# Transformer block: gated feed-forwards, convolution, attention, layer norms, in split fp32

A Trainium2 kernel in raw Bass, and a series of changes to it. Each change is traced through the code, then its result is given.

The sync engine streams weight units of 128 by 1024 floats into four `raw` slots; the scalar engine copies each into one of eight `w_hi` slots, and the vector engine subtracts to get `w_lo`. The tensor engine forms every product with a weight as three matmuls (high by high, high by low, low by high) into `acc`, whose four PSUM banks are two pairs of row tiles. The scalar and vector engines read the finished tiles, and transposes through `tb` turn results into the next left-hand operand, again split into a high and a low part. The engines are ordered against one another by counting semaphores, among them `raw_loaded`, `hi_ready`, `lo_ready` and `unit_used` for the weights, `tile0_full` and `acc_out` for the accumulators, `tr_full`, `lhs_hi` and `lhs_lo` for the operands.

## The inputs

The reference program's inputs, by name, type and shape:

~~~text
x: float32 [1, 256, 2048]
ln1_g: float32 [1, 2048]
ln1_b: float32 [1, 2048]
ffn1_wg: float32 [1, 2048, 5632]
ffn1_wu: float32 [1, 2048, 5632]
ffn1_wd: float32 [1, 5632, 2048]
w_in: float32 [1, 2048, 12288]
conv_dw: float32 [1, 31, 1, 1024]
conv_db: float32 [1, 1024]
conv_ln_g: float32 [1, 1024]
conv_ln_b: float32 [1, 1024]
w_conv_out: float32 [1, 1024, 2048]
w_attn_out: float32 [1, 2048, 2048]
w_out: float32 [1, 2048, 2048]
ln2_g: float32 [1, 2048]
ln2_b: float32 [1, 2048]
ffn2_wg: float32 [1, 2048, 5632]
ffn2_wu: float32 [1, 2048, 5632]
ffn2_wd: float32 [1, 5632, 2048]
ln3_g: float32 [1, 2048]
ln3_b: float32 [1, 2048]
~~~

## The kernel

This version passes the check below. Parts that the changes do not touch are left out, as marked.

~~~python
from contextlib import ExitStack
import numpy as np
import concourse.bass as bass
from concourse import mybir
F32 = mybir.dt.float32
F32R = mybir.dt.float32r
ACT = mybir.ActivationFunctionType
ALU = mybir.AluOpType
AX_X = mybir.AxisListType.X
P = 128
D = 2048
T = 256
TT = T // P
FF = 5632
H = 16
DH = 128
CC = 1024
TAPS = 31
PAD = TAPS - 1
EPS = 1e-5
ALPHA = 2.0 ** 0.25
SCALE = DH ** -0.5
COLS = 512
UK = 2
UNIT = UK * COLS
RAW = 4
SPLIT = 8
GROUP = 4
KD = D // P
UD = KD // UK
KF = FF // P
UF = KF // UK
KC = CC // P
UC = KC // UK
NFF = FF // COLS
ND = D // COLS
BLK = COLS // P
HG = 4
NG = H // HG
NORM_ORDER = ((0, 0), (0, 1), (1, 0), (1, 1), (0, 2), (0, 3), (1, 2), (1, 3))
START = ((slice(0, 2), (0,)), (slice(2, 4), (1,)), (slice(4, 8), (2, 3)), (slice(8, 12), (4, 5)),
         (slice(12, 16), (6, 7)))
SC = 3 * P
class Segment:
    def __init__(self, before, n, chunks, iters):
        self.n, self.chunks, self.iters = n, chunks, iters
        if before is None:
            self.unit0, self.chunk0, self.raw0, self.split0, self.loads0 = 0, 0, 0, 0, [0] * RAW
        else:
            b = before
            self.unit0 = b.unit0 + b.n * b.iters
            self.chunk0 = b.chunk0 + b.chunks * b.iters
            self.raw0, self.split0 = (b.raw0 + b.n) % RAW, (b.split0 + b.n) % SPLIT
            self.loads0 = [x + y * b.iters for x, y in zip(b.loads0, b.loads_per_iteration())]
    def loads_per_iteration(self):
        return [sum(self.raw(j) == s for j in range(self.n)) for s in range(RAW)]
    def raw(self, j):
        return (self.raw0 + j) % RAW
    def split(self, j):
        return (self.split0 + j) % SPLIT
    def unit(self, i, j):
        return self.n * i + (self.unit0 + j)
    def loaded(self, i, j):
        s = self.raw(j)
        earlier = sum(self.raw(k) == s for k in range(j))
        return 16 * self.loads_per_iteration()[s] * i + 16 * (self.loads0[s] + earlier + 1)
    def before(self, i, j, slots):
        back = slots
        if self.n % slots and not (isinstance(i, int) and i == 0):
            back = self.n % slots if j < self.n % slots else self.n % slots + slots
            if j >= slots:
                back = slots
        v = self.unit(i, j) + 1 - back
        return None if isinstance(v, int) and v <= 0 else v
    def chunk(self, i, c):
        return self.chunks * i + (self.chunk0 + c)
# ... lines 77 to 89 left out
def build(nc, stream, xT, x, ln, conv_ln, conv_w, conv_b, consts, out):
    up1, down1, conv_in, first_q, heads, gates, attn_out, conv_out, mix_out, up2, down2 = segments()
    ctx = ExitStack()
    with ctx:
        base = -(-nc.sbuf_base // 64) * 64
        top = [base]
        def place(name, shape, dt=F32, at=None):
            size = 4 * int(np.prod(shape[1:]))
            if at is None:
                at = top[0]
                top[0] += -(-size // 32) * 32
            return nc.alloc_sbuf_tensor_at(name, shape, dt, offset=at)
# ... lines 102 to 128 left out
        def mix(name, shape, dt=F32):
            t = place(name, shape, dt, at=at[0])
            at[0] += 4 * int(np.prod(shape[1:]))
            return t
# ... lines 133 to 147 left out
        cT_hi = place("cT_hi", [P, KC, T], F32R, at=x_at)
        cT_lo = place("cT_lo", [P, KC, T], F32R, at=x_at + 4 * KC * T)
        ct = place("ct", [P, TT, CC], at=x_at + 8 * KC * T)
        cgb = place("cgb", [P, 2, CC], at=x_at + 8 * KC * T + 4 * TT * CC)
        acc = ctx.enter_context(nc.psum_tensor("acc", [P, 4, COLS], F32))
        tb = ctx.enter_context(nc.psum_tensor("tb", [P, 4, COLS], F32))
        def sem(name):
            return ctx.enter_context(nc.semaphore(name))
        raw_loaded = [sem(f"raw_loaded{s}") for s in range(RAW)]
        hi_ready = sem("hi_ready")
        lo_ready = sem("lo_ready")
        unit_used = sem("unit_used")
        tile0_full = sem("tile0_full")
        acc_out = [sem("acc_out0"), sem("acc_out1")]
        tr_full = sem("tr_full")
        lhs_hi = sem("lhs_hi")
        lhs_lo = sem("lhs_lo")
        x_loaded = [sem(f"x_loaded{q}") for q in range(len(START))]
        res_loaded = sem("res_loaded")
        ident_loaded = sem("ident_loaded")
        gb_loaded = sem("gb_loaded")
        cgb_loaded = sem("cgb_loaded")
        alibi_loaded = sem("alibi_loaded")
        cw_loaded = sem("cw_loaded")
        half_ready = sem("half_ready")
        ln_step = sem("ln_step")
        var_ready = sem("var_ready")
        rstd_ready = sem("rstd_ready")
        ln_ready = sem("ln_ready")
        ch_ready = sem("ch_ready")
        conv_step = sem("conv_step")
        qk_ready = sem("qk_ready")
        s_ready = sem("s_ready")
        smax_ready = sem("smax_ready")
        exp_ready = sem("exp_ready")
        p_ready = sem("p_ready")
        pT_ready = sem("pT_ready")
        silu_ready = sem("silu_ready")
        gated = sem("gated")
        merged = sem("merged")
        stored = sem("stored")
        u0_down1 = NFF
        u0_conv = u0_down1 + ND
        u0_q = u0_conv + 2
        u0_heads = u0_q + 1
        u1_heads = NFF + 2
        u0_gates = u0_heads + 2 * NG
        u1_attn = u1_heads + 2 * NG
        u0_convo = u0_gates + ND - 1
        u0_mix = u0_convo + ND
        u0_up2 = u0_mix + ND
        u1_up2 = u1_attn + ND
        u0_down2 = u0_up2 + NFF
        b_up1 = len(START)
        b_ln1 = b_up1 + 2 * NFF
        b_heads = b_ln1 + 8
        b_convt = b_heads + 2 * NG
        b_merge = b_convt + 4
        b_ln2 = b_merge + 2 * ND
        b_up2 = b_ln2 + 8
        t_up1 = 0
        t_ln1 = 2 * NFF
        t_conv = t_ln1 + 8
        t_heads = t_conv + 4
        TH = 2 + 2 + HG + HG + 2
        t_convo = t_heads + TH * NG
        t_convt = t_convo + 4
        t_merge = t_convt + 4
        t_ln2 = t_merge + 2 * ND
        t_up2 = t_ln2 + 8
        def f32(ap):
            return ap.bitcast(F32)
        block = ctx.enter_context(nc.Block())
        @block.sync
        def _(sp):
            def load(seg, i, j):
                v = seg.before(i, j, RAW)
                if v is not None:
                    sp.wait_ge(lo_ready, v)
                src = stream[bass.ds(seg.unit(i, j), 1)].rearrange("a p n -> p (a n)")
                sp.dma_start(raw[:, seg.raw(j)], src).then_inc(raw_loaded[seg.raw(j)], 16)
            def loads(seg, first=0):
                with sp.Fori(first, seg.iters) as i:
                    for j in range(seg.n):
                        load(seg, i, j)
            def load_once(seg):
                for j in range(seg.n):
                    load(seg, 0, j)
            def load_gb(n, dst):
                for k in range(2):
                    sp.dma_start(dst[:, k], ln[2 * n + k:2 * n + k + 1].to_broadcast([P, D])).then_inc(gb_loaded, 16)
            for q, (blocks, units) in enumerate(START):
                sp.dma_start(x_stage[:, blocks], xT[:, blocks]).then_inc(x_loaded[q], 16)
                for j in units:
                    load(up1, 0, j)
            sp.dma_start(ident[:], consts[:, 0:P]).then_inc(ident_loaded, 16)
            load(up1, 0, UD)
            sp.dma_start(res[:], x).then_inc(res_loaded, 16)
            for j in range(UD + 1, up1.n):
                load(up1, 0, j)
            loads(up1, 1)
            load_once(down1)
            loads(down1, 1)
            sp.wait_ge(unit_used, down1.unit(ND - 1, UD))
            load_gb(0, ln_gb[0])
            load_once(conv_in)
            load_once(first_q)
            sp.dma_start(alibi[:], consts[:, P:P + SC + H]).then_inc(alibi_loaded, 16)
            sp.dma_start(cw[:, 0:KC * TAPS], conv_w).then_inc(cw_loaded, 16)
            sp.dma_start(cw[:, KC * TAPS:], conv_b).then_inc(cw_loaded, 16)
            loads(heads)
            loads(gates)
            for j in range(attn_out.n):
                load(attn_out, 0, j)
            sp.wait_ge(unit_used, attn_out.unit(0, 0))
            for k in range(2):
                sp.dma_start(cgb[:, k], conv_ln[k:k + 1].to_broadcast([P, CC])).then_inc(cgb_loaded, 16)
            loads(attn_out, 1)
            load_once(conv_out)
            load_once(mix_out)
            sp.wait_ge(merged, 2 * ND)
            load_gb(1, ln_gb[1])
            loads(mix_out, 1)
            loads(up2)
            load_once(down2)
            loads(down2, 1)
            sp.wait_ge(unit_used, down2.unit(ND - 1, UD))
            load_gb(2, ln_gb[2])
            for n, (t, p) in enumerate((t, p) for t in range(TT) for p in range(ND)):
                sp.wait_ge(ln_ready, 18 + n + 1)
                cols = slice(p * COLS, (p + 1) * COLS)
                sp.dma_start(out[t * P:(t + 1) * P, cols], res[:, t, cols]).then_inc(stored, 16)
            sp.wait_ge(stored, 16 * TT * ND)
        @block.scalar
        def _(act):
            def hi(seg, i, *units):
                for j in units:
                    v = seg.before(i, j, SPLIT)
                    if v is not None:
                        act.wait_ge(unit_used, v)
                    act.wait_ge(raw_loaded[seg.raw(j)], seg.loaded(i, j))
                    act.activation(w_hi[:, seg.split(j)], raw[:, seg.raw(j)], ACT.Copy).then_inc(hi_ready, 1)
            def tile_full(seg, i, c, last, t):
                if t == 0:
                    act.wait_ge(tile0_full, seg.chunk(i, c) + 1)
                else:
                    act.wait_ge(unit_used, seg.unit(i, last) + 1)
            def block_hi(dst, bank, filled):
                act.wait_ge(tr_full, filled)
                act.activation(dst, tb[:, bank].rearrange("p (b n) -> p b n", b=BLK), ACT.Copy).then_inc(lhs_hi, 1)
            def gate(seg, i, func):
                for t in range(TT):
                    tile_full(seg, i, 0, UD - 1, t)
                    act.activation(act_sb[:, t], acc[:, t], func).then_inc(acc_out[0], 1)
            def after_norm(seg, t0):
                def piece_hi(n):
                    t, p = NORM_ORDER[n]
                    block_hi(xT_hi[:, BLK * p:BLK * (p + 1), t * P:(t + 1) * P], 2 * t + p % 2, t0 + n + 1)
# ... lines 306 to 318 left out
            def hidden_hi(i, t0):
                for t in range(TT):
                    block_hi(hT_hi[:, bass.ds(BLK * i, BLK), t * P:(t + 1) * P], t, 2 * i + (t0 + t + 1))
            def up(seg, i, t0, start):
                if start is None:
                    hi(seg, i, 0, 1, 2, 3, 4, 5, 6, 7)
                    hidden_hi(i - 1, t0)
                else:
                    start()
                hi(seg, i, 8, 9, 10, 11)
                gate(seg, i, ACT.Silu)
                hi(seg, i, 12, 13, 14, 15)
            def down(seg, t0):
                hi(seg, 0, *range(8))
                hidden_hi(NFF - 1, t0)
                hi(seg, 0, *range(8, UF))
                with act.Fori(1, ND) as i:
                    hi(seg, i, *range(UF))
            def first():
                for q, (blocks, units) in enumerate(START):
                    act.wait_ge(x_loaded[q], 16)
                    act.activation(xT_hi[:, blocks], x_stage[:, blocks], ACT.Copy).then_inc(lhs_hi, 1)
                    hi(up1, 0, *units)
            up(up1, 0, t_up1, first)
            with act.Fori(1, NFF) as i:
                up(up1, i, t_up1, None)
            down(down1, t_up1)
            def conv_block(n):
                for t in range(TT):
                    act.wait_ge(tr_full, t_conv + 2 * n + t + 1)
                    act.activation(ch[:, BLK * n:BLK * (n + 1), PAD + t * P:PAD + (t + 1) * P],
                                   tb[:, t].rearrange("p (b n) -> p b n", b=BLK), ACT.Copy).then_inc(ch_ready, 1)
            def conv_gate(c, last):
                for t in range(TT):
                    tile_full(conv_in, 0, c, last, t)
                    act.activation(act_sb[:, t], acc[:, t], ACT.Sigmoid).then_inc(acc_out[0], 1)
            after_norm(conv_in, t_ln1)
            hi(conv_in, 0, 8, 9, 10, 11)
# ... lines 357 to 364 left out
            with act.Fori(0, NG) as g:
                tg = TH * g + t_heads
                hi(heads, g, 0, 1, 2, 3)
                for t in range(TT):
                    if t == 0:
                        act.wait_ge(tile0_full, heads.chunk(g, 0))
                        act.wait_ge(tr_full, tg - TH + 4)
                    else:
                        act.wait_ge(unit_used, heads.unit(g, 0))
                    act.activation(act_sb[:, t], acc[:, t], ACT.Copy).then_inc(acc_out[0], 1)
                hi(heads, g, 4, 5, 6, 7)
                for t in range(TT):
                    act.wait_ge(tr_full, tg + (t + 1))
                    act.activation(qT[:, :, t * P:(t + 1) * P], tb[:, t].rearrange("p (b n) -> p b n", b=HG),
                                   ACT.Copy).then_inc(qk_ready, 1)
                hi(heads, g, 8, 9, 10, 11)
                for t in range(TT):
                    tile_full(heads, g, 0, UD - 1, t)
                    act.activation(act_sb[:, t], acc[:, 2 + t], ACT.Copy).then_inc(acc_out[1], 1)
                hi(heads, g, 12, 13, 14, 15)
                for t in range(TT):
                    act.wait_ge(tr_full, tg + (2 + t + 1))
                    act.activation(kT[:, :, t * P:(t + 1) * P], tb[:, 2 + t].rearrange("p (b n) -> p b n", b=HG),
                                   ACT.Copy).then_inc(qk_ready, 1)
                hi(heads, g, 16, 17, 18, 19)
                for t in range(TT):
                    tile_full(heads, g, 1, 2 * UD - 1, t)
                    act.activation(vt[:, t], acc[:, t], ACT.Copy).then_inc(acc_out[0], 1)
                hi(heads, g, 20, 21, 22, 23)
                act.wait_ge(smax_ready, 3 * g + 3)
# ... lines 395 to 400 left out
                for t in range(TT):
                    tile_full(heads, g, 2, 3 * UD - 1, t)
                    act.activation(sig[:, bass.ds(g, 1), t], acc[:, 2 + t:3 + t], ACT.Sigmoid).then_inc(acc_out[1], 1)
                hi(heads, g, 28, 29, 30, 31)
                for h in range(HG):
                    act.wait_ge(tr_full, tg + (8 + h + 1))
                    act.activation(pT[:, h], tb[:, h, 0:SC], ACT.Copy).then_inc(pT_ready, 1)
                for b in range(2):
                    act.wait_ge(tr_full, tg + (12 + b + 1))
                    act.activation(oT_hi[:, bass.ds(4 * g + 2 * b, 2)],
                                   tb[:, b].rearrange("p (h n) -> p h n", h=2), ACT.Copy).then_inc(lhs_hi, 1)
            def conv_out_gate(i):
                for t in range(TT):
                    if t == 0:
                        act.wait_ge(tile0_full, gates.chunk(i - 1, 0))
                    else:
                        act.wait_ge(unit_used, gates.unit(i - 1, 0))
                    act.activation(sig[:, bass.ds(i + (ND - 1), 1), t], acc[:, t:t + 1],
                                   ACT.Sigmoid).then_inc(acc_out[0], 1)
# ... lines 420 to 437 left out
            def merged_hi(c):
                for t in range(TT):
                    block_hi(oT_hi[:, BLK * c:BLK * (c + 1), t * P:(t + 1) * P], 2 * (c % 2) + t,
                             t_merge + 2 * c + t + 1)
# ... lines 442 to 456 left out
        def _(dve):
            steps = [0]
            pieces_done = [0]
            def lo(seg, i, *units):
                for j in units:
                    dve.wait_ge(hi_ready, seg.unit(i, j) + 1)
                    s = seg.split(j)
                    dve.tensor_tensor(w_lo[:, s], raw[:, seg.raw(j)], f32(w_hi[:, s]),
                                      ALU.subtract).then_inc(lo_ready, 1)
            def tile_full(seg, i, c, last, t):
                if t == 0:
                    dve.wait_ge(tile0_full, seg.chunk(i, c) + 1)
                else:
                    dve.wait_ge(unit_used, seg.unit(i, last) + 1)
            def block_lo(dst, hi_part, bank, done):
                dve.wait_ge(lhs_hi, done)
                dve.tensor_tensor(dst, tb[:, bank].rearrange("p (b n) -> p b n", b=BLK), f32(hi_part),
                                  ALU.subtract).then_inc(lhs_lo, 1)
            def step(ins):
                ins.then_inc(ln_step, 1)
                steps[0] += 1
                return steps[0]
            def add_rows(t, cols, seg, i, uses):
                tile_full(seg, i, 0, seg.n - 1, t)
                dve.scalar_tensor_tensor(out=res[:, t, cols], in0=res[:, t, cols], scalar=ALPHA, in1=acc[:, t],
                                         op0=ALU.mult, op1=ALU.add).then_inc(acc_out[0], 1)
            def row_stats(t, c, cols, use):
                dve.wait_ge(acc_out[0], 2 * use + t + 1)
                return dve.bn_stats(stats[:, t, c], res[:, t, cols])
            def finish_stats(t, last, groups):
                dve.wait_ge(ln_step, step(last))
                done = step(dve.bn_aggr(mv[:, t], stats[:, t, 0:groups].rearrange("p a b -> p (a b)")))
                dve.wait_ge(ln_step, done)
                dve.tensor_scalar(var_eps[:, t], mv[:, t, 1:2], EPS, None, ALU.add).then_inc(var_ready, 1)
            def norm_pieces(t, pieces, gb):
# ... lines 492 to 500 left out
                for p, mark in zip(pieces, marks):
                    cols = slice(p * COLS, (p + 1) * COLS)
                    dve.wait_ge(ln_step, mark)
                    dve.scalar_tensor_tensor(out=res[:, t, cols], in0=act_sb[:, p % 2], scalar=rstd[:, t],
                                             in1=gb[:, 1, cols], op0=ALU.mult, op1=ALU.add).then_inc(ln_ready, 1)
            last_cols = slice((ND - 1) * COLS, D)
            def norm(seg, u0, n, b0, nxt):
                gb = ln_gb[n]
                use = u0 + ND - 1
                def piece_lo(m):
                    t, p = NORM_ORDER[m]
                    blocks, rows = slice(BLK * p, BLK * (p + 1)), slice(t * P, (t + 1) * P)
                    block_lo(xT_lo[:, blocks, rows], xT_hi[:, blocks, rows], 2 * t + p % 2, b0 + m + 1)
# ... lines 514 to 540 left out
            rs = [0]
            def hidden(seg, i, last, use):
                for t in range(TT):
                    dve.wait_ge(acc_out[0], 2 * use + (t + 1))
                    tile_full(seg, i, 1, last, t)
                    dve.scalar_tensor_tensor(out=act_sb[:, t], in0=act_sb[:, t], scalar=0.5, in1=acc[:, 2 + t],
                                             op0=ALU.mult, op1=ALU.mult).then_inc(acc_out[1], 1)
            def hidden_lo(i, b0):
                for t in range(TT):
                    rows = slice(t * P, (t + 1) * P)
                    block_lo(hT_lo[:, bass.ds(BLK * i, BLK), rows], hT_hi[:, bass.ds(BLK * i, BLK), rows], t,
                              2 * i + (b0 + t + 1))
            def up(seg, u0, b0, start):
                start()
                lo(seg, 0, *range(8, 16))
                with dve.Fori(1, NFF) as i:
                    lo(seg, i, 0, 1, 2, 3)
                    hidden(seg, i - 1, 2 * UD - 1, i + (u0 - 1))
                    lo(seg, i, 4, 5, 6, 7)
                    hidden_lo(i - 1, b0)
                    lo(seg, i, *range(8, 16))
            def down(seg, before, u_up, u0, b0):
                lo(seg, 0, 0, 1, 2, 3)
                hidden(before, NFF - 1, 2 * UD - 1, u_up + NFF - 1)
                lo(seg, 0, 4, 5, 6, 7)
                hidden_lo(NFF - 1, b0)
                lo(seg, 0, *range(8, UF))
                with dve.Fori(1, ND) as i:
                    rows_before(seg, i, u0, lambda: lo(seg, i, 0, 1), lambda: lo(seg, i, 2, 3, 4))
                    lo(seg, i, *range(5, UF))
            def rows_before(seg, i, u0, ahead, between):
                cols = bass.ds(COLS * (i - 1), COLS)
                ahead()
                add_rows(0, cols, seg, i - 1, None)
                between()
                dve.wait_ge(acc_out[0], 2 * i + (2 * u0 - 1))
                dve.bn_stats(stats[:, 0, bass.ds(i - 1, 1)].rearrange("p a b -> p (a b)"), res[:, 0, cols])
                add_rows(1, cols, seg, i - 1, None)
                dve.wait_ge(acc_out[0], 2 * i + 2 * u0)
                dve.bn_stats(stats[:, 1, bass.ds(i - 1, 1)].rearrange("p a b -> p (a b)"), res[:, 1, cols])
            def first():
                for q, (blocks, units) in enumerate(START):
                    dve.wait_ge(lhs_hi, q + 1)
                    dve.tensor_tensor(xT_lo[:, blocks], x_stage[:, blocks], f32(xT_hi[:, blocks]),
                                      ALU.subtract).then_inc(lhs_lo, 1)
                    lo(up1, 0, *units)
            up(up1, 0, b_up1, first)
            dve.wait_ge(res_loaded, 16)
            down(down1, up1, 0, u0_down1, b_up1)
            norm(down1, u0_down1, 0, b_ln1, conv_in)
            def conv_value(c, last, use):
                for t in range(TT):
                    dve.wait_ge(acc_out[0], 2 * use + t + 1)
                    tile_full(conv_in, 0, c, last, t)
                    dve.tensor_tensor(act_sb[:, t], act_sb[:, t], acc[:, 2 + t], ALU.mult).then_inc(acc_out[1], 1)
            dve.memset(ch[:, :, 0:PAD], 0.0).then_inc(conv_step, 2)
            lo(conv_in, 0, *range(8, 20))
            conv_value(1, 2 * UD - 1, u0_conv)
            lo(conv_in, 0, *range(20, 32))
            lo(first_q, 0, 0, 1, 2, 3)
            conv_value(3, 4 * UD - 1, u0_conv + 1)
# ... lines 602 to 605 left out
            NT = 2 * TAPS
            with dve.Fori(0, NG) as g:
# ... lines 608 to 624 left out
                for h in range(HG):
                    dve.wait_ge(tr_full, tg + (4 + h + 1))
                    dve.scalar_tensor_tensor(out=pr[:, h], in0=alibi[:, 0:SC],
                                             scalar=alibi[:, bass.ds(HG * g + (SC + h), 1)],
                                             in1=tb[:, h, 0:SC], op0=ALU.mult, op1=ALU.add).then_inc(s_ready, 1)
                dve.wait_ge(s_ready, HG * g + HG)
                dve.tensor_reduce(smax[:, 0:HG], pr[:, :, 0:P], AX_X, ALU.max).then_inc(smax_ready, 1)
# ... lines 632 to 650 left out
                for b in range(2):
                    two = bass.ds(4 * g + 2 * b, 2)
                    dve.wait_ge(lhs_hi, 2 * g + (b_heads + b + 1))
                    dve.tensor_tensor(oT_lo[:, two], tb[:, b].rearrange("p (h n) -> p h n", h=2), f32(oT_hi[:, two]),
                                      ALU.subtract).then_inc(lhs_lo, 1)
            with dve.Fori(0, ND - 1) as i:
                lo(gates, i, *range(UD))
            def attn_rows(i):
                for t in range(TT):
                    tile_full(attn_out, i - 1, 0, UD - 1, t)
                    g = sig[:, bass.ds(i - 1, 1), t]
                    dve.tensor_tensor(g, g, acc[:, 2 + t:3 + t], ALU.mult).then_inc(acc_out[1], 1)
# ... lines 663 to 696 left out
            def merge(c):
                for t in range(TT):
                    tile_full(conv_out, 0, c, UC * (c + 1) - 1, t)
                    dve.tensor_tensor(sig[:, ND + c, t], sig[:, ND + c, t], acc[:, t], ALU.mult).then_inc(acc_out[0], 1)
                for t in range(TT):
                    dve.wait_ge(acc_out[0], 2 * (u0_convo + c) + t + 1)
                    dve.tensor_tensor(sig[:, c, t], sig[:, c, t], sig[:, ND + c, t], ALU.add).then_inc(merged, 1)
            def merged_lo(c):
                for t in range(TT):
                    blocks, rows = slice(BLK * c, BLK * (c + 1)), slice(t * P, (t + 1) * P)
                    block_lo(oT_lo[:, blocks, rows], oT_hi[:, blocks, rows], 2 * (c % 2) + t,
                              b_merge + 2 * c + t + 1)
# ... lines 709 to 732 left out
            dve.wait_ge(rstd_ready, rs[0] + 1)
            norm_pieces(0, (0, 1), ln_gb[2])
            add_rows(1, last_cols, down2, ND - 1, use)
            finish_stats(1, row_stats(1, ND - 1, last_cols, use), ND)
            norm_pieces(0, (2, 3), ln_gb[2])
            dve.wait_ge(rstd_ready, rs[0] + 2)
            norm_pieces(1, (0, 1), ln_gb[2])
            norm_pieces(1, (2, 3), ln_gb[2])
        @block.gpsimd
        def _(pool):
            nc.gpsimd.memset(minus_half[:], -0.5).then_inc(half_ready, 1)
            pool.wait_ge(half_ready, 1)
            for n in range(4 * TT):
                pool.wait_ge(var_ready, n + 1)
                nc.gpsimd.tensor_tensor(rstd[:, n % TT], var_eps[:, n % TT], minus_half[:],
                                        ALU.pow).then_inc(rstd_ready, 1)
        @block.tensor
        def _(pe):
            def product(out_ap, x, k, rows, s, b, begin, end):
                cols = slice(b * COLS, (b + 1) * COLS)
                pe.matmul(out_ap, x[0][:, k, rows], w_hi[:, s, cols], start=begin, stop=False)
                pe.matmul(out_ap, x[0][:, k, rows], w_lo[:, s, cols], start=False, stop=False)
                return pe.matmul(out_ap, x[1][:, k, rows], w_hi[:, s, cols], start=False, stop=end)
            def groups_of(n):
                size = (n - 1) % GROUP + 1
                return [range(0, size)] + [range(j, j + GROUP) for j in range(size, n, GROUP)]
            def chunk(seg, i, j0, n, pair, x, use, groups=None, after={}, ready={}):
                for units in groups or groups_of(n):
                    for t in range(TT):
                        rows = slice(t * P, (t + 1) * P)
                        if units[0] == 0:
                            v = 2 * use + (t - 1)
                            if not (isinstance(v, int) and v <= 0):
                                pe.wait_ge(acc_out[pair], v)
                        for j in units:
                            if t == 0:
                                pe.wait_ge(lo_ready, seg.unit(i, j0 + j) + 1)
                            if (j, t) in ready:
                                ready[(j, t)]()
                            for b in range(UK):
                                mm = product(acc[:, 2 * pair + t], x, UK * j + b, rows, seg.split(j0 + j), b,
                                             j == 0 and b == 0, j == n - 1 and b == UK - 1)
                            if t == 1:
                                mm.then_inc(unit_used, 1)
                            elif j == n - 1:
                                mm.then_inc(tile0_full, 1)
                            if (j, t) in after:
                                after[(j, t)]()
            def rows_out(seg, u0, x, behind_last, tail):
                g = groups_of(seg.n)
                with pe.Fori(1, ND) as i:
                    chunk(seg, i - 1, 0, seg.n, 0, x, i + (u0 - 1), groups=g[-tail:])
                    chunk(seg, i, 0, seg.n, 0, x, i + u0, groups=g[:-tail])
                chunk(seg, ND - 1, 0, seg.n, 0, x, u0 + ND - 1, groups=[range(g[-tail][0], seg.n)], after=behind_last)
            def turn(bank, blocks):
                for n, b in enumerate(blocks):
                    mm = pe.transpose(tb[:, bank, n * P:(n + 1) * P], b, ident[:])
                mm.then_inc(tr_full, 1)
            def turn_act(bank, t):
                turn(bank, [act_sb[:, t, n * P:(n + 1) * P] for n in range(BLK)])
            xT = (xT_hi, xT_lo)
            hT = (hT_hi, hT_lo)
            oT = (oT_hi, oT_lo)
            cT = (cT_hi, cT_lo)
            def wait_lhs(n):
                return lambda: pe.wait_ge(lhs_lo, n)
            def turn_hidden(i, u1, b0):
                for t in range(TT):
                    pe.wait_ge(acc_out[1], 2 * i + (2 * u1 + t + 1))
                    pe.wait_ge(lhs_lo, 2 * i + (b0 + t - 1))
                    turn_act(t, t)
            def up(seg, u0, u1, b0, after, ready):
                chunk(seg, 0, 0, UD, 0, xT, u0, after=after, ready=ready)
                chunk(seg, 0, UD, UD, 1, xT, u1)
                with pe.Fori(1, NFF) as i:
                    chunk(seg, i, 0, UD, 0, xT, i + u0, after={(3, 0): lambda: turn_hidden(i - 1, u1, b0)})
                    chunk(seg, i, UD, UD, 1, xT, i + u1)
            def down(seg, u0, u1, b0, behind_last, tail):
                chunk(seg, 0, 0, UF, 0, hT, u0, groups=groups_of(UF)[:-tail],
                      ready={(0, 0): wait_lhs(b0 + 2 * (NFF - 1))},
                      after={(groups_of(UF)[0][-1], 1): lambda: turn_hidden(NFF - 1, u1, b0)})
                pe.wait_ge(lhs_lo, b0 + 2 * NFF)
                rows_out(seg, u0, hT, behind_last, tail)
            def turn_piece(n, r0, b0):
                t, p = NORM_ORDER[n]
                pe.wait_ge(ln_ready, r0 + n + 1)
                pe.wait_ge(lhs_lo, b0 if n < 4 else b0 + n - 3)
                turn(2 * t + p % 2, [res[:, t, p * COLS + k * P:p * COLS + (k + 1) * P] for k in range(BLK)])
            def turns_before(seg, r0, b0):
                return {(seg.n - 2, 1): lambda: turn_piece(0, r0, b0), (seg.n - 1, 1): lambda: turn_piece(1, r0, b0)}
            def turns_behind(r0, b0):
                places = [(2, 0), (3, 0), (1, 1), (2, 1), (6, 0), (7, 0)]
                after = {at: (lambda n=n: turn_piece(n, r0, b0)) for n, at in enumerate(places, 2)}
                needed = [(0, 0), (2, 0), (0, 1), (2, 1), (4, 0), (6, 0), (4, 1), (6, 1)]
                return after, {at: wait_lhs(b0 + n + 1) for n, at in enumerate(needed)}
            up(up1, 0, 0, b_up1, {}, {(units[0], 0): wait_lhs(q + 1) for q, (_, units) in enumerate(START)})
            pe.wait_ge(ident_loaded, 16)
            down(down1, u0_down1, 0, b_up1, turns_before(down1, 0, b_ln1), 1)
            def turn_conv(n):
                for t in range(TT):
                    pe.wait_ge(acc_out[1], 2 * (NFF + n) + t + 1)
                    if n == 1:
                        pe.wait_ge(ch_ready, t + 1)
                    turn_act(t, t)
            after, ready = turns_behind(0, b_ln1)
            chunk(conv_in, 0, 0, UD, 0, xT, u0_conv, after=after, ready=ready)
            chunk(conv_in, 0, UD, UD, 1, xT, NFF)
            chunk(conv_in, 0, 2 * UD, UD, 0, xT, u0_conv + 1, after={(3, 0): lambda: turn_conv(0)})
            chunk(conv_in, 0, 3 * UD, UD, 1, xT, NFF + 1)
            chunk(first_q, 0, 0, UD, 0, xT, u0_q, after={(3, 0): lambda: turn_conv(1)})
            pe.wait_ge(ch_ready, 4)
            with pe.Fori(0, NG) as g:
                def turn_q():
                    for t in range(TT):
                        pe.wait_ge(acc_out[0], 2 * (2 * g) + (2 * u0_heads + t - 1))
                        pe.wait_ge(lhs_lo, 2 * g + b_heads)
                        turn_act(t, t)
                def turn_k():
                    for t in range(TT):
                        pe.wait_ge(acc_out[1], 2 * (2 * g) + (2 * u1_heads + t + 1))
                        turn_act(2 + t, t)
                def scores():
                    pe.wait_ge(qk_ready, 4 * g + 4)
                    for h in range(HG):
                        pe.matmul(tb[:, h, 0:P], qT[:, h, 0:P], kT[:, h, 0:P], start=True, stop=True)
                        pe.matmul(tb[:, h, P:SC], qT[:, h, P:T], kT[:, h, :], start=True,
                                  stop=True).then_inc(tr_full, 1)
                def turn_p():
                    pe.wait_ge(p_ready, (2 * HG + 1) * g + (2 * HG + 1))
                    for h in range(HG):
                        turn(h, [pr[:, h, n * P:(n + 1) * P] for n in range(3)])
                def outputs():
                    pe.wait_ge(pT_ready, HG * g + HG)
                    for h in range(HG):
                        o = tb[:, h // 2, (h % 2) * T:(h % 2 + 1) * T]
                        cols = slice(h * DH, (h + 1) * DH)
                        pe.matmul(o, vt[:, 0, cols], pT[:, h, 0:T], start=True, stop=False)
                        mm = pe.matmul(o[:, P:T], vt[:, 1, cols], pT[:, h, T:SC], start=False, stop=True)
                        if h % 2 == 1:
                            mm.then_inc(tr_full, 1)
                chunk(heads, g, 0, UD, 1, xT, 2 * g + u1_heads, after={(3, 0): turn_q})
                chunk(heads, g, UD, UD, 0, xT, 2 * g + u0_heads, after={(3, 0): turn_k, (7, 0): scores})
# ... lines 875 to 878 left out
            def turn_conv_out():
                pe.wait_ge(conv_step, 2 * TAPS * NG + 2)
                for t in range(TT):
                    for half in range(2):
                        turn(2 * t + half, [ch[:, BLK * half + n, PAD + t * P:PAD + (t + 1) * P] for n in range(BLK)])
            def turn_conv_rows():
                for t in range(TT):
                    pe.wait_ge(silu_ready, t + 1)
                    for half in range(2):
                        turn(2 * t + half, [ct[:, t, half * COLS + n * P:half * COLS + (n + 1) * P] for n in range(BLK)])
            chunk(attn_out, 0, 0, UD, 1, oT, u1_attn, ready={(0, 0): wait_lhs(b_convt)}, after={(3, 0): turn_conv_out})
            chunk(attn_out, 1, 0, UD, 1, oT, u1_attn + 1, after={(3, 0): turn_conv_rows})
            with pe.Fori(2, ND) as i:
                chunk(attn_out, i, 0, UD, 1, oT, i + u1_attn)
            def turn_merged(c):
                for t in range(TT):
                    pe.wait_ge(merged, 2 * c + t + 1)
                    if c >= 2:
                        pe.wait_ge(lhs_lo, b_merge + 2 * (c - 2) + t + 1)
                    turn(2 * (c % 2) + t, [sig[:, c, t, n * P:(n + 1) * P] for n in range(BLK)])
            for c in range(ND):
                chunk(conv_out, 0, c * UC, UC, 0, cT, u0_convo + c, ready={(0, 0): wait_lhs(b_merge)} if c == 0 else {},
                      after={(3, 0): lambda: turn_merged(c - 1)} if c else {})
            chunk(mix_out, 0, 0, UD, 0, oT, u0_mix, groups=groups_of(UD)[:1], ready={(0, 0): wait_lhs(b_merge + 4)},
                  after={(3, 0): lambda: turn_merged(ND - 1)})
            pe.wait_ge(lhs_lo, b_ln2)
            rows_out(mix_out, u0_mix, oT, turns_before(mix_out, 10, b_ln2), 1)
            after, ready = turns_behind(10, b_ln2)
            up(up2, u0_up2, u1_up2, b_up2, after, ready)
            down(down2, u0_down2, u1_up2, b_up2, {}, 2)
def units_of(w, col0):
    c = w[:, col0:col0 + COLS]
    return c.reshape(-1, UK, P, COLS).transpose(0, 2, 1, 3).reshape(-1, P, UNIT)
# ... lines 912 to 916 left out
    def ffn(wg, wu, wd):
        for c in range(NFF):
            parts.extend([units_of(wg, c * COLS), units_of(wu, c * COLS)])
        parts.extend(units_of(wd, c * COLS) for c in range(ND))
# ... lines 921 to 933 left out
def shape_constants():
    c = np.zeros((P, P + SC + H), np.float32)
    c[:, 0:P] = np.eye(P, dtype=np.float32)
    q = np.arange(P)[:, None]
    k = np.arange(P)[None, :]
    causal = np.where(k <= q, k - q, -1e37)
    c[:, P:P + SC] = np.concatenate([causal, k - (q + P), causal], axis=1)
    c[:, P + SC:] = [2.0 ** (-8.0 * (h + 1) / H) / SCALE for h in range(H)]
    return c
def kernel(**inputs):
# ... lines 944 to 958 left out
    args = [nc.dram_tensor(f"in_{n}", a.shape, mybir.dt.from_np(a.dtype), kind="ExternalInput").ap()
            for n, a in arrays.items()]
    out = nc.dram_tensor("out_0", (T, D), F32, kind="ExternalOutput").ap()
# ... lines 962 to 965 left out
~~~

## The check

Each version is built for the chip and then run in the instruction-level simulator with its race detector on. The run must end, and the outputs must be finite and agree with the reference within bounds. A version can fail by a data race (a PSUM bank conflict among them), a semaphore race, a deadlock, NaN or inf, wrong values, a read of memory that it has not written, or a refusal by the build. The simulator fills memory that was never written with NaN and refuses most reads of bytes that still belong to an earlier tile.

## Change 1, to the kernel above

~~~diff
--- before.py
+++ after.py
@@ -198,7 +198,7 @@
         u0_up2 = u0_mix + ND
         u1_up2 = u1_attn + ND
         u0_down2 = u0_up2 + NFF
-        b_up1 = len(START)
+        b_up1 = len(START) + UK
         b_ln1 = b_up1 + 2 * NFF
         b_heads = b_ln1 + 8
         b_convt = b_heads + 2 * NG
~~~

The change raises `b_up1` from `len(START)` to `len(START) + UK`, and with it every later base that is computed from it. Two things are to be checked: whether `lhs_hi` and `lhs_lo` are raised exactly `b_up1` times before the first hidden block, and whether the bases from `b_ln1` on keep their distances from one another.

`START` has five entries. For each, `first` on the scalar engine raises `lhs_hi` once, and `first` on the vector engine raises `lhs_lo` once, so both stand at 5 when the loops of `up` begin. `b_up1` is now 5 + 2 = 7.

On trip 1 the tensor engine reaches `turn_hidden(i - 1, u1, b0)` after unit 3 of tile 0. For t = 0 it waits for `lhs_lo` 2 · 0 + (7 + 0 - 1) = 6 before it turns anything. The sixth raise belongs to `hidden_lo(i - 1, b0)`, whose `block_lo` waits for `lhs_hi` 7 + 0 + 1 = 8. The next raise of `lhs_hi` past 5 is in `hidden_hi`, whose first copy waits for `tr_full` 1. That count is raised by the very transposes held back by `lhs_lo`. The tensor, scalar and vector engines wait on one another.

The later bases are each computed from the one before: `b_ln1` is `b_up1 + 2 * NFF`, `b_heads` is `b_ln1 + 8`, and so on. Their distances are unchanged, but all of them stand two above the raises, and the loop never gets past the first block.

Verdict: it deadlocks.

Result: the version deadlocked.

~~~text
DeadlockException: Deadlock detected!
simulate(): machine quiescent with 21 timeline(s) still parked — deadlock:
  core 0 I-10287: parked on DeviceAcquire { device: Engine { engine: Pool, component: WAIT_STAGE }, role: OTHER, parts: DeviceParts { mask: 65535, mode: 0 } }
  core 0 I-10313: parked on SemWait { wait: SyncWait { sync_type: semaphore, id: 105, ant_name: Some("lo_ready"), wait_mode: sem_ge_reg, wait_value: None, wait_reg: Some("SP_tmp_209") }, receive_overhead_ns: 0 }
  core 0 I-10443: parked on SemWait { wait: SyncWait { sync_type: semaphore, id: 110, ant_name: Some("tr_full"), wait_mode: sem_ge_reg, wait_value: None, wait_reg: Some("Activation_tmp_1674") }, receive_overhead_ns: 4 }
[cut]
~~~

## Change 2, to the kernel above

~~~diff
--- before.py
+++ after.py
@@ -38,8 +38,8 @@
 HG = 4
 NG = H // HG
 NORM_ORDER = ((0, 0), (0, 1), (1, 0), (1, 1), (0, 2), (0, 3), (1, 2), (1, 3))
-START = ((slice(0, 2), (0,)), (slice(2, 4), (1,)), (slice(4, 8), (2, 3)), (slice(8, 12), (4, 5)),
-         (slice(12, 16), (6, 7)))
+START = ((slice(2, 4), (1,)), (slice(4, 8), (2, 3)), (slice(8, 12), (4, 5)), (slice(12, 16), (6, 7)))
+WARM = 2
 SC = 3 * P
 class Segment:
     def __init__(self, before, n, chunks, iters):
@@ -163,6 +163,11 @@
         lhs_hi = sem("lhs_hi")
         lhs_lo = sem("lhs_lo")
         x_loaded = [sem(f"x_loaded{q}") for q in range(len(START))]
+        x_first = [sem(f"x_first{k}") for k in range(UK)]
+        half_loaded = sem("half_loaded")
+        half_hi = sem("half_hi")
+        half_lo = sem("half_lo")
+        zeros_ready = sem("zeros_ready")
         res_loaded = sem("res_loaded")
         ident_loaded = sem("ident_loaded")
         gb_loaded = sem("gb_loaded")
@@ -198,7 +203,7 @@
         u0_up2 = u0_mix + ND
         u1_up2 = u1_attn + ND
         u0_down2 = u0_up2 + NFF
-        b_up1 = len(START)
+        b_up1 = len(START) + UK
         b_ln1 = b_up1 + 2 * NFF
         b_heads = b_ln1 + 8
         b_convt = b_heads + 2 * NG
@@ -236,6 +241,11 @@
             def load_gb(n, dst):
                 for k in range(2):
                     sp.dma_start(dst[:, k], ln[2 * n + k:2 * n + k + 1].to_broadcast([P, D])).then_inc(gb_loaded, 16)
+            for k in range(UK):
+                cols = slice(k * COLS, (k + 1) * COLS)
+                sp.dma_start(x_stage[:, k], xT[:, k]).then_inc(x_first[k], 16)
+                sp.dma_start(raw[:, 0, cols], stream[0, :, cols]).then_inc(
+                    half_loaded if k == 0 else raw_loaded[0], 16)
             for q, (blocks, units) in enumerate(START):
                 sp.dma_start(x_stage[:, blocks], xT[:, blocks]).then_inc(x_loaded[q], 16)
                 for j in units:
@@ -335,6 +345,13 @@
                 with act.Fori(1, ND) as i:
                     hi(seg, i, *range(UF))
             def first():
+                for k in range(UK):
+                    cols = slice(k * COLS, (k + 1) * COLS)
+                    act.wait_ge(x_first[k], 16)
+                    act.activation(xT_hi[:, k], x_stage[:, k], ACT.Copy).then_inc(lhs_hi, 1)
+                    act.wait_ge(half_loaded if k == 0 else raw_loaded[0], 16)
+                    act.activation(w_hi[:, 0, cols], raw[:, 0, cols], ACT.Copy).then_inc(
+                        half_hi if k == 0 else hi_ready, 1)
                 for q, (blocks, units) in enumerate(START):
                     act.wait_ge(x_loaded[q], 16)
                     act.activation(xT_hi[:, blocks], x_stage[:, blocks], ACT.Copy).then_inc(lhs_hi, 1)
@@ -579,8 +596,16 @@
                 dve.wait_ge(acc_out[0], 2 * i + 2 * u0)
                 dve.bn_stats(stats[:, 1, bass.ds(i - 1, 1)].rearrange("p a b -> p (a b)"), res[:, 1, cols])
             def first():
+                dve.memset(act_sb[:], 0.0).then_inc(zeros_ready, 1)
+                for k in range(UK):
+                    cols = slice(k * COLS, (k + 1) * COLS)
+                    dve.wait_ge(lhs_hi, k + 1)
+                    dve.tensor_tensor(xT_lo[:, k], x_stage[:, k], f32(xT_hi[:, k]), ALU.subtract).then_inc(lhs_lo, 1)
+                    dve.wait_ge(half_hi if k == 0 else hi_ready, 1)
+                    dve.tensor_tensor(w_lo[:, 0, cols], raw[:, 0, cols], f32(w_hi[:, 0, cols]),
+                                      ALU.subtract).then_inc(half_lo if k == 0 else lo_ready, 1)
                 for q, (blocks, units) in enumerate(START):
-                    dve.wait_ge(lhs_hi, q + 1)
+                    dve.wait_ge(lhs_hi, UK + q + 1)
                     dve.tensor_tensor(xT_lo[:, blocks], x_stage[:, blocks], f32(xT_hi[:, blocks]),
                                       ALU.subtract).then_inc(lhs_lo, 1)
                     lo(up1, 0, *units)
@@ -765,11 +790,15 @@
                             if not (isinstance(v, int) and v <= 0):
                                 pe.wait_ge(acc_out[pair], v)
                         for j in units:
-                            if t == 0:
+                            halves = seg is up1 and isinstance(i, int) and i == 0 and j0 + j == 0
+                            if t == 0 and not halves:
                                 pe.wait_ge(lo_ready, seg.unit(i, j0 + j) + 1)
                             if (j, t) in ready:
                                 ready[(j, t)]()
                             for b in range(UK):
+                                if halves and t == 0:
+                                    pe.wait_ge(lhs_lo, b + 1)
+                                    pe.wait_ge(half_lo if b == 0 else lo_ready, 1)
                                 mm = product(acc[:, 2 * pair + t], x, UK * j + b, rows, seg.split(j0 + j), b,
                                              j == 0 and b == 0, j == n - 1 and b == UK - 1)
                             if t == 1:
~~~

The change loads, splits and awaits the first unit of `up1` and its two `xT` blocks in halves, drops that entry from `START`, adds `UK` to `b_up1`, and zeroes `act_sb`. Two things are to be checked: whether `raw[:, 0]` is reloaded only after both halves have been read, and whether the tensor engine's waits put each matmul behind the writes of the `xT_lo` blocks it reads.

`raw[:, 0]` is loaded next for unit 4, where `seg.before(i, j, RAW)` gives 4 + 1 - 4 = 1, a wait for `lo_ready` 1. The first half's subtraction raises `half_lo`; only the second half's raises `lo_ready`. Each follows its wait on `half_hi` or `hi_ready`, so both copies out of `raw` are done. The Trainium skill's PSUM page calls the VectorE queue strict FIFO, which puts the first subtraction ahead of the second. `raw_loaded[0]` still rises by 16 for unit 0, so unit 4's count of 32 is right.

Product b of unit 0 reads block k = b and stands behind `lhs_lo` b + 1 and `half_lo` or `lo_ready`; tile 1 follows those waits. At units 1, 2, 4 and 6, `wait_lhs(q + 1)` is two short of the raise for the blocks of units 1 to 7. Their own `lo_ready` wait covers it, because `first` subtracts into `xT_lo[:, blocks]` ahead of `lo(up1, 0, *units)` on that FIFO queue. The raises total 2 + 4 = 6 = `b_up1`. The zeroing of `act_sb` precedes all of them, and `gate` waits for `tile0_full` behind them.

Verdict: it passes the check.

Result: the version passed the check.

## Change 3, on top of change 2

~~~diff
--- before.py
+++ after.py
@@ -854,7 +854,10 @@
                 after = {at: (lambda n=n: turn_piece(n, r0, b0)) for n, at in enumerate(places, 2)}
                 needed = [(0, 0), (2, 0), (0, 1), (2, 1), (4, 0), (6, 0), (4, 1), (6, 1)]
                 return after, {at: wait_lhs(b0 + n + 1) for n, at in enumerate(needed)}
-            up(up1, 0, 0, b_up1, {}, {(units[0], 0): wait_lhs(q + 1) for q, (_, units) in enumerate(START)})
+            pe.wait_ge(zeros_ready, 1)
+            for _ in range(WARM):
+                pe.matmul(tb[:, 0], act_sb[:, 1, 0:P], act_sb[:, 0], start=True, stop=True)
+            up(up1, 0, 0, b_up1, {}, {(units[0], 0): wait_lhs(UK + q + 1) for q, (_, units) in enumerate(START)})
             pe.wait_ge(ident_loaded, 16)
             down(down1, u0_down1, 0, b_up1, turns_before(down1, 0, b_ln1), 1)
             def turn_conv(n):
~~~

The change issues `WARM` matmuls from the zeroed `act_sb` into `tb[:, 0]` before `up1`, and raises the `lhs_lo` counts awaited for its units to `UK + q + 1`. Two things are to be checked: whether the new matmuls' accesses to `act_sb` and `tb` are ordered against all other uses, and whether `first` reaches each awaited `lhs_lo` count without needing a later matmul.

`dve.memset(act_sb[:], 0.0).then_inc(zeros_ready, 1)` writes both operands, and `pe.wait_ge(zeros_ready, 1)` stands before the two matmuls. `act_sb` is next written by `gate`, after `tile0_full` 1, which a later matmul of unit 7 raises. Matmuls complete in program order by the Trainium skill's TensorE page, so the reads have ended. `tb[:, 0]` is next written by the transposes of `turn_hidden` on the same engine. The scalar engine reads it after `tr_full` 1 from those transposes, and the vector engine after `lhs_hi` 6 + 0 + 1 = 7, raised by that scalar read. Every access to the bank is ordered.

The awaited counts are 3, 4, 5 and 6, at units 1, 2, 4 and 6. `first` raises `lhs_lo` twice for the halves and once for each of four `START` entries, behind the same count of `lhs_hi`. For units below 8, `seg.before(i, j, SPLIT)` returns `None`, so `hi` has no `unit_used` wait. Loads of units 4 to 7 wait for `lo_ready` 1 to 4, raised by earlier subtractions. All six raises arrive without a matmul.

Verdict: it passes the check.

Result: the version passed the check.
